# A change to a kernel

A Trainium2 kernel in raw Bass. Each change is traced through the code before it is run; then its result is given, and at the end why.

## The inputs

From the reference program:

~~~python
D_MODEL = 1024
BATCH = 1
SEQ = 1024
DEPTH = 2
DEC_BATCH = 8
DEC_SEQ = 16
PAST_LEN = 1024
CHUNK = 64
Q_BLOCK = 128
N_EVEN = (DEPTH + 1) // 2
N_ODD = DEPTH // 2
DN_ALPHA = (2.0 * DEPTH) ** 0.25
DN_BETA = (8.0 * DEPTH) ** -0.25
LN_EPS = 1e-5
NORM_EPS = 1e-6
ROPE_THETA = 500000.0
MLA_HEADS = 8
MLA_Q_LORA = 256
MLA_KV_LORA = 256
MLA_NOPE = 64
MLA_ROPE = 32
MLA_V = 64
MLA_SCALE = (MLA_NOPE + MLA_ROPE) ** -0.5
RET_HEADS = 8
RET_DK = 64
RET_DV = 64
RET_THETA = 10000.0
GLA_HEADS = 4
GLA_DK = 64
GLA_DV = 128
GLA_LOW_RANK = 16
GLA_GATE_NORM = 16.0
SWA_HEADS = 8
SWA_KV_HEADS = 2
SWA_GROUP = SWA_HEADS // SWA_KV_HEADS
SWA_HD = 64
WINDOW = 128
WINDOW_CHUNKS = WINDOW // CHUNK
SWA_ROT = SWA_HD // 4
SWA_SCALE = SWA_HD ** -0.5
D_FF = 2816
CONV_W = 3
EVEN_SIZES = (MLA_Q_LORA, MLA_KV_LORA, MLA_ROPE, RET_HEADS * RET_DK, RET_HEADS * RET_DK, RET_HEADS * RET_DV, RET_HEADS * RET_DV)
IN_EVEN = sum(EVEN_SIZES)
IN_ODD = sum(ODD_SIZES)
~~~

The reference program's inputs, by name, type and shape:

~~~text
x_prompt: float32 [1, 1024, 1024]
x_sample: float32 [8, 16, 1024]
cache_mla_ckv: float32 [1, 8, 1024, 256]
cache_mla_kpe: float32 [1, 8, 1024, 32]
state_ret: float32 [1, 8, 8, 64, 64]
state_gla: float32 [1, 8, 4, 64, 128]
cache_swa_k: float32 [1, 8, 128, 2, 64]
cache_swa_v: float32 [1, 8, 128, 2, 64]
state_ffn_conv: float32 [2, 8, 2, 5632]
w_in_even: float32 [1, 1024, 2592]
mla_q_norm: float32 [1, 256]
mla_w_uq: float32 [1, 256, 768]
mla_kv_norm: float32 [1, 256]
mla_w_ukv: float32 [1, 256, 1024]
ret_norm: float32 [1, 512]
w_out_even: float32 [1, 1024, 1024]
w_in_odd: float32 [1, 1024, 2320]
gla_w_a2: float32 [1, 16, 256]
gla_b_a: float32 [1, 256]
gla_norm: float32 [1, 512]
swa_sinks: float32 [1, 8]
w_out_odd: float32 [1, 1024, 1024]
ffn_w_up: float32 [2, 1024, 5632]
ffn_conv_w: float32 [2, 3, 5632]
ffn_conv_b: float32 [2, 5632]
ffn_w_down: float32 [2, 2816, 1024]
ln_mix_g: float32 [2, 1024]
ln_mix_b: float32 [2, 1024]
ln_ffn_g: float32 [2, 1024]
ln_ffn_b: float32 [2, 1024]
~~~

## The kernel

This version passes the check below. Parts that the changes do not touch are left out, as marked.

~~~python
from contextlib import contextmanager
import numpy as np
import concourse.bass as bass
from concourse import mybir
F = mybir.dt.float32
R = mybir.dt.float32r
ACT = mybir.ActivationFunctionType
ALU = mybir.AluOpType
AX = mybir.AxisListType
P = 128
D = 1024
KD = D // P
SEQ = 1024
TP = SEQ // P
NT = TP + 1
TOK = NT * P
NB = 8
ST = 16
# ... lines 19 to 21 left out
NORM_EPS = 1e-6
# ... lines 23 to 26 left out
FF = 2816
NJ = FF // P
GRP = 384
UW = 2 + SEQ + NB * (2 + ST)
US = 2 + SEQ
class Chain:
    def __init__(self, eng, sem):
        self.eng, self.sem, self.done, self.n, self.i, self.per = eng, sem, 0, 0, None, 0
# ... lines 35 to 40 left out
        self.done, self.n, self.per = self.done + self.n, 0, per
# ... lines 42 to 45 left out
        self.done, self.n, self.i = self.done + count * per, 0, None
class Ctx:
    def __init__(self, nc, A):
        self.nc, self.A = nc, A
    def sb(self, name, shape, dt=F):
        return self.nc.alloc_sbuf_tensor(name, shape, dt)
    def sem(self, name):
        return self.nc.alloc_semaphore(name=name)
def one(ap, i):
    return ap[bass.ds(i, 1)].squeeze(0)
class Split:
    def __init__(self, c, name, n, width, src, ring=4):
        self.c, self.n, self.width, self.src, self.ring = c, n, width, src, ring
        self.raw = c.sb(name + "_raw", [P, ring, width])
        self.hi = c.sb(name + "_hi", [P, n, width], R)
        self.lo = c.sb(name + "_lo", [P, n, width], R)
        self.ld = [c.sem(f"{name}_loaded{s}") for s in range(ring)]
        self.w_hi = c.sem(name + "_hi_done")
        self.w_split = [c.sem(f"{name}_split_{e}") for e in ("pool", "dve")]
    def load(self, sp, i=0):
        for k in range(self.n):
            sp.wait_ge(self.w_split[k % 2], i * (self.n // 2) + k // 2 + 1)
            sp.dma_start(self.raw[:, k % self.ring, :], self.src(i, k)).then_inc(self.ld[k % self.ring], 16)
    def make_hi(self, act, i=0, ks=None):
        for k in ks or range(self.n):
            act.wait_ge(self.ld[k % self.ring], i * (self.n // self.ring) * 16 + (k // self.ring + 1) * 16)
            self.c.nc.scalar.activation(self.hi[:, k, :], self.raw[:, k % self.ring, :], ACT.Copy).then_inc(self.w_hi, 1)
# ... lines 73 to 75 left out
    def make_lo(self, eng, ops, half, i=0):
        for k in range(half, self.n, 2):
            eng.wait_ge(self.w_hi, i * self.n + k + 1)
            ops.tensor_tensor(self.lo[:, k, :], self.raw[:, k % self.ring, :],
                              self.hi[:, k, :].bitcast(F), ALU.subtract).then_inc(self.w_split[half], 1)
    def wait(self, pe, k, i=0):
        pe.wait_ge(self.w_split[k % 2], i * (self.n // 2) + k // 2 + 1 + self.ring // 2)
def mm3(nc, out, a, b, first, last):
    nc.tensor.matmul(out, a[0], b[0], start=first, stop=False)
    nc.tensor.matmul(out, a[0], b[1], start=False, stop=False)
    return nc.tensor.matmul(out, a[1], b[0], start=False, stop=last)
def project_tile(c, pe, w, t, out, cols, i=0):
    for k in range(KD):
        if t == 0:
            w.wait(pe, k, i)
        xs = slice(t * P, (t + 1) * P)
        last = mm3(c.nc, out, (c.xTh[:, k, xs], c.xTl[:, k, xs]), (w.hi[:, k, cols], w.lo[:, k, cols]),
                   k == 0, k == KD - 1)
    return last
def phase_latents(c, M):
    nc, A, PS = c.nc, c.A, c.PS
    whi = c.sb("wlat_hi", [P, KD, 640], R)
    wlo = c.sb("wlat_lo", [P, KD, 640], R)
# ... lines 99 to 101 left out
    nrm = c.sb("lat_norm", [P, 512])
# ... lines 103 to 105 left out
    (xh, wh, xlo, wlp, wlv, prj, ev, tr, tev, kp, kr, rs_in, rs_out, nd, ld, outs, dch, ach, kept) = (c.sem("lat_" + n) for n in names)
# ... lines 107 to 112 left out
    def raw(k):
        return latTf[:, 640 * k:640 * (k + 1)] if k < KD - 1 else latf[:, 7 * 512:7 * 512 + 640]
# ... lines 115 to 124 left out
    with nc.Block() as block:
        @block.sync
        def _(sp):
# ... lines 128 to 141 left out
        def _(pool):
# ... lines 143 to 146 left out
        def _(pe):
            def tile(t, k):
                xs = slice(t * P, (t + 1) * P)
                return mm3(nc, PS[:, BANK[t % 3], :], (c.xTh[:, k, xs], c.xTl[:, k, xs]), (whi[:, k, 0:512], wlo[:, k, 0:512]),
                           k == 0, k == KD - 1)
            def kpe(g, k):
                xs = slice(g * GRP, (g + 1) * GRP)
# ... lines 154 to 188 left out
        def _(act):
# ... lines 190 to 221 left out
        def _(dve):
# ... lines 223 to 243 left out
            def kpe(g):
                dve.wait_ge(kp, g + 1)
                xs = slice(g * GRP, (g + 1) * GRP)
# ... lines 247 to 261 left out
def phase_mla_prompt(c, M):
    nc, A, PS = c.nc, c.A, c.PS
# ... lines 264 to 274 left out
    (wvl, wl, rl, wtl, prj, pa, pd, kcp, sc, nms, ex, inv, scl, tr, ptd, pta, pv, ow, dch) = (c.sem("mla_" + s) for s in names)
    ROWS = 96 + TP
    PAIRS = MLA_H // 2
    UNITS = PAIRS * TP * 2
    ORDER = (0, 3, 1, 4, 2, 5, 6, 7)
    EARLY = (("k", 0, 0), ("q", 0, 0), ("q", 1, 0), ("q", 0, 1), ("q", 1, 1))
    LATE = (("k", 0, 1), ("q", 0, 2), ("q", 1, 2), ("abs", 0, 0), ("abs", 1, 0))
# ... lines 282 to 284 left out
    PLAN = [(-1, 0) + p for p in EARLY + tuple(("v", 0, t) for t in range(3))] + [(p[0], 0) + p[1:] for p in FIRST]
# ... lines 286 to 307 left out
    with nc.Block() as block:
        @block.sync
        def _(sp):
            def load(r):
                h = slice(2 * r, 2 * r + 2)
                if r:
                    sp.wait_ge(pa, index(r - 1, "q", 1, 2) + 1)
                sp.dma_start(wk[:], A["w_uk"][h].rearrange("h p s n -> p s h n")).then_inc(wl, 16)
                sp.dma_start(wq[:], A["w_uq"][h].rearrange("h p s n -> p h s n")).then_inc(wl, 16)
# ... lines 317 to 334 left out
        def _(pe):
            def piece(j):
                _, r, kind, x, g = PLAN[j]
# ... lines 338 to 380 left out
            def values(p):
                r, i, _ = unit(2 * p)
# ... lines 383 to 410 left out
        def _(act):
            def piece(j):
                _, r, kind, x, g = PLAN[j]
# ... lines 414 to 438 left out
            def write_out(p):
                r, i, _ = unit(2 * p)
# ... lines 441 to 454 left out
        def _(pool):
# ... lines 456 to 460 left out
        def _(dve):
            link = Chain(dve, dch)
            def piece(j):
                _, r, kind, x, g = PLAN[j]
# ... lines 465 to 467 left out
                xs = slice(g * GRP, (g + 1) * GRP)
# ... lines 469 to 502 left out
def phase_mla_sample(c, M):
    nc, A, PS = c.nc, c.A, c.PS
# ... lines 505 to 517 left out
    (kl0, kl1, ol_, vl0, vl1, qd, sc, nms, ex, tr, pt, pv, orr, otr, otd, uv, dch) = (c.sem("ms_" + s) for s in names)
# ... lines 519 to 534 left out
    with nc.Block() as block:
        @block.gpsimd
        def _(pool):
# ... lines 538 to 544 left out
        def _(sp):
# ... lines 546 to 553 left out
        def _(pe):
# ... lines 555 to 595 left out
        def _(act):
# ... lines 597 to 612 left out
        def _(dve):
# ... lines 614 to 619 left out
            def step(b, s, now, last1, last2):
# ... lines 621 to 627 left out
                if last2:
                    dve.wait_ge(pv, b - 1)
                    dve.wait_ge(rcd, b - 1)
                    dve.wait_ge(otr, b - 1)
                    nc.vector.tensor_scalar(ol[:], PS[:, 6, 0:256], ri[:, s:s + 1], None, ALU.mult).then_inc(orr, 1)
# ... lines 633 to 637 left out
            dve.wait_ge(ol_, 16)
            prepare(0, 0)
# ... lines 640 to 646 stand in the diff
    HH = 2 if ret else 1
    W = 2 * DK + 2 * P
    w = Split(c, tag + "w", KD, W, lambda i, k: A["w_" + tag][i, k])
    qk = c.sb(tag + "_qk", [P, 3, 2 * DK])
    vz = c.sb(tag + "_v", [P, 4, HH * P])
# ... lines 652 to 669 stand in the diff
        rp = c.sb("ret_pow", [P, 2, 4 * 4])
        rG = c.sb("ret_decay", [P, 4, 2])
        blk = c.sb("ret_blocks", [P, P])
        ta = c.sb("ret_ta", [P, 4, HD])
# ... lines 674 to 679 stand in the diff
    TURNS = 4
# ... lines 681 to 687 stand in the diff
            sp.dma_start(nrm[:], A[tag + "_norm"].partition_broadcast(P)).then_inc(cl, 16)
            if ret:
# ... lines 690 to 695 left out
            for i in range(TURNS):
                if i:
                    sp.wait_ge(s0u, i)
                if ret:
                    for h in range(2):
                        sp.dma_start(S0[64 * h:64 * h + 64, :, 64 * h:64 * h + 64],
                                     A["state_ret"][:, 2 * i + h].rearrange("b k v -> k b v")).then_inc(s0l, 16)
                else:
# ... lines 704 to 709 stand in the diff
                        sp.dma_start(A["o_ret_p"][2 * i + h], S[64 * h:64 * h + 64, TP % 3, 64 * h:64 * h + 64]).then_inc(outs, 16)
                else:
                    sp.dma_start(A["o_gla_p"][i], S[:, TP % 3, :]).then_inc(outs, 16)
                sp.wait_ge(s1r, i + 1)
                if ret:
                    for h in range(2):
                        sp.dma_start(A["o_ret_s"][:, 2 * i + h].rearrange("b k v -> k b v"),
# ... lines 717 to 724 stand in the diff
            nc.gpsimd.memset(S0[:], 0.0)
            nc.gpsimd.memset(vz[:], 0.0)
            nc.gpsimd.memset(QK[:], 0.0)
            if not ret:
                nc.gpsimd.memset(Sc[:], 0.0)
            nc.gpsimd.memset(Qm[:], 0.0).then_inc(qz, 1)
            w.make_lo(pool, nc.gpsimd, 0, 0)
# ... lines 732 to 742 left out
        def _(pe):
            def project(n):
                i, t = n // NT, n % NT
                xs = slice(t * P, (t + 1) * P)
# ... lines 747 to 813 left out
        @block.scalar
        def _(act):
            def make_hi(i, ks):
                for k in ks:
                    if i:
                        if k < KD - 1:
                            act.wait_ge(cu, (KD - 1) * (i - 1) + k + 1)
# ... lines 821 to 831 stand in the diff
                nxt = s // NT + 1
                roll = s % NT == TP and nxt < TURNS
                if roll:
                    make_hi(nxt, range(4))
                if s < TILES:
                    n, i, t = s, s // NT, s % NT
                    act.wait_ge(prj, n + 1)
                    if t == 0 and i >= 2:
                        act.wait_ge(td, i - 1)
                    src = PS[:, n % 2, 2 * DK:2 * DK + P]
                    nc.scalar.activation(values(n), src.rearrange("p (h d) -> p h d", h=2) if ret else src, ACT.Copy)
                    nc.scalar.activation(sg[:, i % 2, t, :], PS[:, n % 2, 2 * DK + P:W], ACT.Silu).then_inc(vgr, 1)
                if 0 <= s - 1 < TILES:
# ... lines 845 to 851 left out
                    if ret:
                        nc.scalar.activation(QK[64:P, n % 3, 2, :], PS[64:P, 2, 0:P], ACT.Copy)
                    nc.scalar.activation(QK[0:64, n % 3, 1, :], PS[0:64, 2, 0:P], ACT.Copy).then_inc(qkT, 1)
                if roll:
                    make_hi(nxt, range(4, KD))
                if 0 <= s - 3 < TILES:
                    n, i, t = s - 3, (s - 3) // NT, (s - 3) % NT
# ... lines 859 to 866 stand in the diff
            hs = lambda ap: ap.unsqueeze(1).broadcast_to([P, 4, ap.shape[-1]])
            def make_lo(i, ks):
                for k in ks:
                    dve.wait_ge(w.w_hi, i * KD + k + 1)
                    nc.vector.tensor_tensor(w.lo[:, k, :], w.raw[:, k % w.ring, :], w.hi[:, k, :].bitcast(F),
                                            ALU.subtract).then_inc(w.w_split[1], 1)
# ... lines 873 to 889 left out
            def mask_and_state(n):
# ... lines 891 to 909 left out
                else:
                    dve.wait_ge(kv, n + 1)
                    dve.wait_ge(s0l, 16 * HH * (i + 1))
                    if i:
                        dve.wait_ge(out1, 16 * HH * i)
                    link(nc.vector.tensor_tensor(SN[:].rearrange("p b v -> p (b v)"), PS[0:DK, 6:8, :].rearrange("p b n -> p (b n)"),
                                                 S0[0:DK].rearrange("p b v -> p (b v)"), ALU.add))
                    if i + 1 < TURNS:
                        link(nc.vector.memset(S[:, 0, :], 0.0))
                        dve.sem_inc(sr, 1)
                    if ret:
                        full, g = SN[:].rearrange("p b v -> p (b v)"), rG[:, i, 1:2]
                        nc.vector.tensor_scalar(full, full, g, None, ALU.mult).then_inc(s1r, 1)
                    else:
# ... lines 924 to 955 stand in the diff
            for s in range(TILES + 2):
                nxt = s // NT + 1
                roll = s % NT == TP and nxt < TURNS
                if roll:
                    make_lo(nxt, (1, 3))
                if s < TILES:
                    rotate(s)
                if s >= 2:
                    mask_and_state(s - 2)
                if roll:
# ... lines 966 to 975 stand in the diff
    w = Split(c, "swaw", KD, W, lambda i, k: A["w_swa"][i, k])
    qk = c.sb("swa_qk", [P, 3, 320])
    v = c.sb("swa_v", [P, NT, HD + 16])
    KT = c.sb("swa_kT", [P, TOK])
# ... lines 980 to 995 left out
    (cl, ckl, cvl, prj, cu, qkr, vr, tr, qkT, sc, nms, ex, ptt, ptd, pta, pv, ow, ko, outs, ost, dch, cpy, on) = (c.sem("swa_" + s) for s in names)
    names = ("logits", "logits_kept", "logs", "gates", "sums", "sums_kept", "decay_sums", "act")
    (lg, lgk, ln, gt, su, suk, dsu, ach) = (c.sem("gate_" + s) for s in names)
    SCALE = HD ** -0.5
    ORDER = (TP,) + tuple(range(TP))
    TILES, UNITS = 2 * NT, 2 * (TP + 2)
# ... lines 1002 to 1009 left out
    def heads(m):
        return 2 if unit(m)[1] == TP else 4
# ... lines 1012 to 1015 left out
    SUMS = ((0, (0, 1)), (1, (2, 3)), (2, (4, 5)), (0, (6, 7)), (1, (8,)))
    with nc.Block() as block:
        @block.sync
        def _(sp):
# ... lines 1020 to 1051 left out
        def _(pool):
# ... lines 1053 to 1066 left out
        def _(pe):
            def project(n, ks):
                i, t = where(n)
                xs = slice(t * P, (t + 1) * P)
# ... lines 1071 to 1161 left out
            def sums(b):
                bank, tiles = SUMS[b]
# ... lines 1164 to 1208 left out
        def _(act):
            def make_hi(i, ks):
                for k in ks:
                    if i:
                        if k < KD - 1:
                            act.wait_ge(cu, k + 1)
                        else:
                            act.wait_ge(prj, NT)
                    w.make_hi(act, i, (k,))
# ... lines 1218 to 1256 left out
            eB = G.eB[:].rearrange("p t n -> p (t n)")
            eN = G.eN[:].rearrange("p t n -> p (t n)")
            def gate(s):
                if s == 12:
                    act.wait_ge(lgk, NT)
                    nc.scalar.activation(eB, eN, ACT.Abs).then_inc(ach, 1)
                if s == 13:
                    act.wait_ge(ach, 1)
                    nc.scalar.activation(eB, eB, ACT.Exp, scale=-1.0).then_inc(ach, 1)
                if s == 14:
                    act.wait_ge(ach, 2)
                    nc.scalar.activation(eB, eB, ACT.Ln, bias=1.0).then_inc(ln, 1)
# ... lines 1269 to 1293 left out
        def _(dve):
            link = Chain(dve, dch)
            hs = lambda ap: ap.unsqueeze(1).broadcast_to([P, 5, ap.shape[-1]])
            def make_lo(i, ks):
                for k in ks:
                    dve.wait_ge(w.w_hi, i * KD + k + 1)
                    nc.vector.tensor_tensor(w.lo[:, k, :], w.raw[:, k % w.ring, :], w.hi[:, k, :].bitcast(F),
                                            ALU.subtract).then_inc(w.w_split[1], 1)
# ... lines 1302 to 1357 left out
            def keep_sums(b):
                bank, tiles = SUMS[b]
# ... lines 1360 to 1391 left out
class Norm:
    def __init__(self, c, tag, gain, bias):
        self.c, self.nc, self.gain, self.bias = c, c.nc, gain, bias
        self.sts = c.sb(tag + "sts", [P, 2, 6])
        self.mv = c.sb(tag + "mv", [P, 2, 2])
        self.nb = c.sb(tag + "negmean", [P, 2])
        self.eps = c.sb(tag + "eps", [P, 1])
        names = ("eps", "stats", "std", "rstd", "normed", "scaled", "x_ready")
        self.ep, self.var, self.std, self.rs, self.nd, self.gd, self.xr = (c.sem(tag + s) for s in names)
# ... lines 1401 to 1415 left out
    def rstd(self, dve, link, t):
# ... lines 1417 to 1420 left out
        dve.sem_inc(self.rs, 1)
    def normalise(self, act, t):
        act.wait_ge(self.rs, t + 1)
        x = self.c.XM[:, t, :]
        self.nc.scalar.activation(x, x, ACT.Identity, bias=self.nb[:, t % 2:t % 2 + 1], scale=self.mv[:, t % 2, 1:2]).then_inc(self.nd, 1)
    def scale(self, pool, t):
        pool.wait_ge(self.nd, t + 1)
        x = self.c.XM[:, t, :]
        self.nc.gpsimd.tensor_tensor(x, x, self.gain, ALU.mult).then_inc(self.gd, 1)
    def add_bias(self, dve, t):
# ... lines 1431 to 1488 stand in the diff
    (cl, la, lb, ld, uh, us, dh, dsp, um, ur, c0, cvd, hl, sk, si, gr, ghd, gs, dm, ad, outs, fch, cch,
     fgl, fxt, fxh, fxlo, ys) = (c.sem(tag + s) for s in names)
    lab = (la, lb)
    LAST = NJ - 1
    ORDER0 = ((0, 0), (0, 1), (1, 0), (1, 1), (0, 2), (1, 2))
    HALVES = 2 * NT
    ADDED = HALVES * (NJ - 3)
    down_bank = lambda n: 3 + n % 5
    def ge(eng, sem, v):
        if not isinstance(v, int) or v > 0:
            eng.wait_ge(sem, v)
# ... lines 1500 to 1505 left out
    def pairs(eng, step):
        with eng.Fori(0, (NJ - 2) // 2) as r:
            step(2 * r + 1, 1)
            step(2 * r + 2, 0)
    def tile(t):
# ... lines 1511 to 1523 stand in the diff
            sp.dma_start(cw[:], A["conv_w"][layer]).then_inc(cl, 16)
            for t in range(NT):
                if t < 2:
                    sp.wait_ge(mws[t], 3)
                else:
                    sp.wait_ge(xu, t - 1)
                sp.dma_start(xin[:, t % 2, :], resid[t]).then_inc(xl[t % 2], 16)
                if t == 1:
                    for half, n in enumerate(("ln_mix_g", "ln_mix_b")):
                        sp.wait_ge(mws[half], 4)
                        sp.dma_start(mgb[:, half, :], A[n][layer].partition_broadcast(P)).then_inc(gl_, 16)
            sp.wait_ge(om, NT)
            sp.dma_start(old[:], A["conv_old"][layer]).then_inc(cl, 16)
# ... lines 1537 to 1544 left out
            sp.wait_ge(us, 2 * NJ)
            sp.dma_start(fg[:], A["ln_ffn_g"][layer].partition_broadcast(P)).then_inc(fgl, 16)
            sp.wait_ge(cvd, 2 * NJ)
            sp.wait_ge(sk, 2 * NJ)
            sp.dma_start(fb[:], A["ln_ffn_b"][layer].partition_broadcast(P)).then_inc(fgl, 16)
            sp.dma_start(A["o_conv"][layer], new[:]).then_inc(outs, 16)
            for t in range(NT):
                sp.wait_ge(fnorm.xr, t + 1)
                sp.dma_start(dst[t], XM[:, t, :]).then_inc(ys, 16)
            sp.wait_ge(outs, 16)
            sp.wait_ge(ys, 16 * NT)
# ... lines 1556 to 1564 stand in the diff
                pool.wait_ge(uh, 2 * j + ab + 1)
                nc.gpsimd.tensor_tensor(wlo[:, ab].rearrange("p k n -> p (k n)"), wraw[:, ab, :],
                                        whi[:, ab].rearrange("p k n -> p (k n)").bitcast(F), ALU.subtract).then_inc(us, 1)
            def halos(j):
                for ab in range(2):
                    ge(pool, cvd, 2 * j + ab - 1)
                    halo = u[:, ab, US:].rearrange("p (b t) -> p b t", b=NB)[:, :, 0:2]
                    nc.gpsimd.tensor_copy(halo, old[:, ab, cols(j, 16, 16)].rearrange("p (b t) -> p b t", b=NB)).then_inc(hl, 1)
            def split_down(j, par):
                pool.wait_ge(dh, j + 1)
                lo, hi = (dlz[:], dhz[:]) if par is None else (dlo[:, par, :], dhi[:, par, :])
                nc.gpsimd.tensor_tensor(lo, draw[:], hi.bitcast(F), ALU.subtract).then_inc(dsp, 1)
# ... lines 1577 to 1615 left out
            pool.wait_ge(fgl, 32)
            for t in range(NT):
                fnorm.scale(pool, t)
# ... lines 1619 to 1624 stand in the diff
                    last = nc.tensor.transpose(PS[:, k // 4, (k % 4) * P:(k % 4 + 1) * P], XM[:, t, k * P:(k + 1) * P], c.ident[:])
                last.then_inc(mt, 1)
            def x_t(t):
                pe.wait_ge(mnorm.xr, t + 1)
                if t:
                    pe.wait_ge(xlo, t)
# ... lines 1631 to 1642 stand in the diff
                for k in range(KD):
                    last = mm3(nc, PS[:, q, 0:GRP], (whi[:, ab, k, :], wlo[:, ab, k, :]), (xTh[:, k, xs], xTl[:, k, xs]),
                               k == 0, k == KD - 1)
# ... lines 1646 to 1655 left out
            def down(j, par):
                pe.wait_ge(gs, j + 1)
                pe.wait_ge(dsp, j + 1)
                for n in range(HALVES):
                    ge(pe, ad, HALVES * j + max(n - 4, 0) + 1)
                    half_down(PS[:, down_bank(n), :], (gh[:, par], gl[:, par]), (dhi[:, par], dlo[:, par]), n // 2, n % 2, True, True).then_inc(dm, 1)
            def f_t(t):
# ... lines 1663 to 1665 left out
                for k in range(KD):
                    last = nc.tensor.transpose(PS[:, 6 + k // 4, (k % 4) * P:(k % 4 + 1) * P], XM[:, t, k * P:(k + 1) * P], c.ident[:])
                last.then_inc(fxt, 1)
            def tail_bank(n, half):
                pe.wait_ge(ad, 1 + ADDED + max(n - 2, 0))
                return PS[:, 2 * (n % 3) + half, :]
            mix_t(0)
            for t in range(NT):
# ... lines 1674 to 1688 stand in the diff
                if p in (2, 3):
                    pe.wait_ge(ur, p - 1)
                if p == 4:
                    pe.wait_ge(xu, NT)
                    pe.wait_ge(xlo, NT)
# ... lines 1694 to 1731 left out
        def _(act):
# ... lines 1733 to 1763 left out
            def silu_and_hi(j, par):
# ... lines 1765 to 1768 left out
                nc.scalar.activation(hi, gf[:], ACT.Copy).then_inc(ghd, 1)
            def step(j, par):
                act.wait_ge(dm, HALVES * j - HALVES + 1)
                hi_down(j, par)
                for ab in range(2):
# ... lines 1774 to 1777 left out
                    centre_tap(j, ab, 6 * j + 3 * ab + 3)
                    if par is not None:
# ... lines 1780 to 1788 stand in the diff
                if t >= 3:
                    x_hi(t - 3)
                if t == NT - 1:
                    act.wait_ge(lh, 1)
# ... lines 1793 to 1829 left out
        def _(dve):
# ... lines 1831 to 1833 left out
            def mix_lo(t):
                dve.wait_ge(mh, t + 1)
                if AS_IS:
                    nc.vector.tensor_tensor(xTl[:, 0:AS_IS, tile(t)], by_k(XM[:, t, 0:AS_IS * P]), xTh[:, 0:AS_IS, tile(t)].bitcast(F), ALU.subtract)
                nc.vector.tensor_tensor(xTl[:, AS_IS:, tile(t)], by_k(flat(AS_IS // 4, 2)), xTh[:, AS_IS:, tile(t)].bitcast(F), ALU.subtract).then_inc(ml, 1)
            def x_lo(t):
# ... lines 1840 to 1849 stand in the diff
                if t >= 3:
                    x_lo(t - 3)
                if t >= 1:
                    mnorm.add_bias(dve, t - 1)
                dve.wait_ge(om, t + 1)
                dve.wait_ge(xl[t % 2], 16 * (t // 2 + 1))
                link(nc.vector.scalar_tensor_tensor(XM[:, t, :], xin[:, t % 2, :], ALPHA, flat(2 + 2 * (t % 2), 4 + 2 * (t % 2)), ALU.mult, ALU.add))
                dve.sem_inc(xu, 1)
# ... lines 1858 to 1868 left out
            def gate(j):
                dve.wait_ge(si, j + 1)
                dve.wait_ge(cvd, 2 * j + 2)
                ge(dve, gs, j)
                nc.vector.tensor_tensor(gf[:, 0:SEQ], cv[:, 0, 2:US], cv[:, 1, 2:US], ALU.mult)
                new_a, new_b = (cv[:, ab, US:].rearrange("p (b t) -> p b t", b=NB)[:, :, 2:] for ab in range(2))
                nc.vector.tensor_tensor(gf[:, SEQ:].rearrange("p (b t) -> p b t", b=NB), new_a, new_b, ALU.mult).then_inc(gr, 1)
            def add(j, n):
# ... lines 1877 to 1926 left out
class Bag:
    pass
def build(nc, A, mask_columns, stages=99):
    c = Ctx(nc, A)
    c.at = mask_columns
    c.xTh = c.sb("xT_hi", [P, KD, TOK], R)
    c.xTl = c.sb("xT_lo", [P, KD, TOK], R)
    c.XM = c.sb("x_or_mix", [P, NT, D])
    c.ident = c.sb("ident", [P, P])
    c.PS = nc.alloc_psum_tensor("psum", [P, 8, 512], F)
    c.masks = c.sb("masks", list(A["masks"].shape))
    def run(phase, *args):
        with nc.cleanup_on_exit():
            phase(c, *args)
    with nc.cleanup_on_exit():
# ... lines 1942 to 1944 left out
        M.T = c.sb("mla_tab", [P, TOK])
        M.ckv_s = c.sb("ckv_new", [P, 256])
        run(phase_latents, M)
        M.qabs = c.sb("q_abs", [P, 2, MLA_H, P])
        M.qpe = c.sb("q_pe", [P, MLA_H, P])
        M.wuv = c.sb("w_uv", [P, 2, 512])
        if stages > 1:
# ... lines 1952 to 1973 stand in the diff
    return np.cos(ang).astype(np.float32), np.sin(ang).astype(np.float32)
def constants():
# ... lines 1976 to 1991 left out
        parts, at = [], 0
# ... lines 1993 to 2005 left out
        for half in range(2):
# ... lines 2007 to 2016 left out
    tiles = lambda a: np.ascontiguousarray(a.reshape(NT, P, -1).transpose(1, 0, 2))
# ... lines 2018 to 2036 left out
def layout(x):
    f = {n: np.asarray(a) for n, a in x.items()}
    out = {}
    xs = np.concatenate([f["x_prompt"].reshape(SEQ, D), f["x_sample"].reshape(P, D)])
# ... lines 2041 to 2078 left out
    ck, cv = f["cache_swa_k"][0], f["cache_swa_v"][0]
# ... lines 2080 to 2088 left out
    old = f["state_ffn_conv"].reshape(2, NB * 2, 2, NJ, P)
# ... lines 2090 to 2099 left out
def returned(o):
# ... lines 2101 to 2105 left out
    for n in ("k", "v"):
        new = o["o_swa_" + n]
# ... lines 2108 to 2122 left out
    A = {n[3:]: nc.dram_tensor(n, a.shape, mybir.dt.from_np(a.dtype), kind="ExternalInput").ap() for n, a in arrays.items()}
    for n, shape in OUTPUTS.items():
        A[n] = nc.dram_tensor(n, shape, F, kind="ExternalOutput").ap()
# ... lines 2126 to 2129 left out
~~~

## The check

Each version is built for the chip and then run in the instruction-level simulator with its race detector on. The run must end, and the outputs must be finite and agree with the reference within bounds. A version can fail by a data race, a semaphore race, a deadlock, NaN or inf, wrong values, a read of memory that it has not written, or a refusal by the build. The simulator fills memory that was never written with NaN and refuses most reads of bytes that still belong to an earlier tile.

## Change 1, to the kernel above

~~~diff
--- before.py
+++ after.py
@@ -640,7 +640,30 @@
             slots(dve, step)
             dve.wait_ge(uv, 1)
             nc.vector.tensor_copy(c.XM[:, TP, 0:512], PS[:, 0, :])
-def phase_linear(c, ret, G=None):
+class MixWeights:
+    def __init__(self, c, layer, base):
+        self.c, self.layer, self.base, self.size = c, layer, base, 96256
+        tag = f"tk{layer}_"
+        self.ring = self.at(tag + "mix_wraw", 0, [P, 4, D])
+        self.w = self.at(tag + "mix_w", 16384, [P, KD, 2, 2, 512], R)
+        self.mld = [c.sem(f"{tag}mw_loaded{s}") for s in range(4)]
+        self.mwd, self.mwp, self.mwv = (c.sem(tag + n) for n in ("mw_hi", "mw_lo_pool", "mw_lo_dve"))
+    def at(self, name, offset, shape, dt=F):
+        assert offset % 32 == 0 and offset + 4 * int(np.prod(shape[1:])) <= self.size, name
+        return self.c.nc.alloc_sbuf_tensor_at(name, shape, dt, offset=self.base + offset)
+    def raw(self, k):
+        return self.ring[:, k % 4, :].rearrange("p (h n) -> p h n", h=2)
+    def load(self, sp, k):
+        if k >= 4:
+            sp.wait_ge((self.mwp, self.mwv)[k % 2], (k - 4) // 2 + 1)
+        sp.dma_start(self.ring[:, k % 4, :], self.c.A[f"w_out{self.layer}"][k]).then_inc(self.mld[k % 4], 16)
+    def make_hi(self, act, k):
+        act.wait_ge(self.mld[k % 4], 16 * (k // 4 + 1))
+        self.c.nc.scalar.activation(self.w[:, k, 0], self.raw(k), ACT.Copy).then_inc(self.mwd, 1)
+    def make_lo(self, eng, ops, k, done):
+        eng.wait_ge(self.mwd, k + 1)
+        ops.tensor_tensor(self.w[:, k, 1], self.raw(k), self.w[:, k, 0].bitcast(F), ALU.subtract).then_inc(done, 1)
+def phase_linear(c, block, ret, X, G=None):
     nc, A, PS = c.nc, c.A, c.PS
     tag = "ret" if ret else "gla"
     DK = P if ret else 64
@@ -652,18 +675,12 @@
     base = 512 if ret else 0
     def values(n):
         return vz[:, n % 4, :].rearrange("p (b d) -> p b d", d=64)[:, 0::3, :] if ret else vz[:, n % 4, :]
-    sg = c.sb(tag + "_gate", [P, 2, NT, P])
     QK = c.sb(tag + "_qkT", [P, 3, 1 + HH, P])
     PT = c.sb(tag + "_pT", [P, 2, HH, P])
-    S = c.sb(tag + "_state", [DK, 3, P])
     tS = c.sb(tag + "_kv", [DK, P])
     S0 = c.sb(tag + "_s0", [P, NB, P])
-    SN = c.sb(tag + "_s1", [DK, NB, P])
     Qm = c.sb(tag + "_qTm", [P, NB, P])
     vm = c.sb(tag + "_vm", [P, NB, P])
-    squares = c.sb(tag + "_squares", [P, NT * P])
-    st = c.sb(tag + "_stat", [P, NT * HH])
-    nrm = c.sb(tag + "_normw", [P, 512])
     if ret:
         rC = c.sb("ret_cos", [P, NT, HD])
         rS = c.sb("ret_sin", [P, NT, HD])
@@ -674,6 +691,12 @@
         tb = c.sb("ret_tb", [P, 4, HD])
     else:
         Sc = c.sb("gla_sc", [P, 2, P])
+    S = c.sb(tag + "_state", [DK, 3, P])
+    sg = c.sb(tag + "_gate", [P, 2, NT, P])
+    squares = c.sb(tag + "_squares", [P, NT * P])
+    st = c.sb(tag + "_stat", [P, NT * HH])
+    nrm = c.sb(tag + "_normw", [P, 512])
+    SN = c.sb(tag + "_s1", [DK, NB, P])
     names = ("consts", "projected", "chunk_used", "qk_ready", "vg_ready", "transposed", "qkT_ready", "scored", "pT_ready", "kv_done", "state_ready",
              "pv_done", "o_ready", "stats", "rstd", "turn_done", "vm_ready", "s0_loaded", "stored", "s1_ready", "dve", "act", "zeroed", "s0_used", "sc_ready", "s1_stored")
     (cl, prj, cu, qkr, vgr, tr, qkT, sc, ptr, kv, sr, pv, orr, sti, sto, td, vmr, s0l, outs, s1r, dch, ach, qz, s0u, scr, out1) = (c.sem(f"{tag}_{s}") for s in names)
@@ -681,7 +704,10 @@
     TILES = TURNS * NT
     tri = c.masks[:, c.at["TRI"]:c.at["TRI"] + P]
     tris = c.masks[:, c.at["TRIS"]:c.at["TRIS"] + P]
-    with nc.Block() as block:
+    EARLY, LATE = range(0, 5), range(5, NT)
+    out = Bag()
+    out.td, out.orr, out.pv, out.s1r, out.outs, out.out1, out.norms = td, orr, pv, s1r, outs, out1, TURNS + 1
+    if True:
         @block.sync
         def _(sp):
             w.load(sp, 0)
@@ -704,6 +730,11 @@
                     sp.dma_start(S0[0:DK], A["state_gla"][:, i].rearrange("b k v -> k b v")).then_inc(s0l, 16)
                 if i + 1 < TURNS:
                     w.load(sp, i + 1)
+                else:
+                    sp.wait_ge(prj, TILES)
+                    sp.wait_ge(qkr, TILES)
+                    for k in range(4):
+                        X.load(sp, k)
                 sp.wait_ge(sr, 9 * i + 9)
                 if ret:
                     for h in range(2):
@@ -717,8 +748,6 @@
                                      SN[64 * h:64 * h + 64, :, 64 * h:64 * h + 64]).then_inc(out1, 16)
                 else:
                     sp.dma_start(A["o_gla_s"][:, i].rearrange("b k v -> k b v"), SN[:]).then_inc(out1, 16)
-            sp.wait_ge(outs, 16 * HH * TURNS)
-            sp.wait_ge(out1, 16 * HH * TURNS)
         @block.gpsimd
         def _(pool):
             w.free_slots(pool)
@@ -821,11 +850,13 @@
                         else:
                             act.wait_ge(prj, 9 * i)
                     w.make_hi(act, i, (k,))
-            def finish_stats(i):
-                act.wait_ge(sti, i + 1)
-                nc.scalar.activation(st[:], st[:], ACT.Ln).then_inc(ach, 1)
-                act.wait_ge(ach, i + 1)
-                nc.scalar.activation(st[:], st[:], ACT.Exp, scale=-0.5).then_inc(sto, 1)
+            def finish_stats(part, tiles):
+                s = st[:, HH * tiles[0]:HH * (tiles[-1] + 1)]
+                act.wait_ge(sti, part + 1)
+                nc.scalar.activation(s, s, ACT.Ln).then_inc(ach, 1)
+                act.wait_ge(ach, part + 1)
+                nc.scalar.activation(s, s, ACT.Exp, scale=-0.5).then_inc(sto, 1)
+            out.finish_stats = lambda: finish_stats(TURNS, LATE)
             act.wait_ge(qz, 1)
             make_hi(0, range(KD))
             for s in range(TILES + 3):
@@ -859,8 +890,16 @@
                     act.wait_ge(pv, n + 1)
                     nc.scalar.activation(c.XM[:, t, base + P * i:base + P * (i + 1)], PS[:, 5, 0:P], ACT.Copy).then_inc(orr, 1)
                 if s >= NT + 4 and (s - 4) % NT == 0:
-                    finish_stats((s - 4) // NT - 1)
-            finish_stats(TURNS - 1)
+                    finish_stats((s - 4) // NT - 1, range(NT))
+                if s == TILES:
+                    finish_stats(TURNS - 1, EARLY)
+                if s == TILES + 1:
+                    act.wait_ge(prj, TILES)
+                    act.wait_ge(qkr, TILES)
+                    X.make_hi(act, 0)
+                if s == TILES + 2:
+                    X.make_hi(act, 1)
+                    X.make_hi(act, 2)
         @block.vector
         def _(dve):
             link = Chain(dve, dch)
@@ -924,32 +963,43 @@
                         g = G.decs[:, NB * i:NB * i + NB].unsqueeze(2).broadcast_to([DK, NB, P])
                         nc.vector.tensor_tensor(SN[:], SN[:], g, ALU.mult).then_inc(s1r, 1)
             dv = P // HH
-            stb = st[:].rearrange("p (t h) -> p t h", h=HH).unsqueeze(3).broadcast_to([P, NT, HH, dv])
-            big = squares[:].rearrange("p (t h d) -> p t h d", h=HH, d=dv)
-            def turn_out(i):
-                return c.XM[:, :, base + P * i:base + P * (i + 1)]
-            def centre(i):
-                dve.wait_ge(orr, 9 * i + 9)
-                dve.wait_ge(pv, 9 * i + 9)
-                dve.sem_inc(s0u, 1)
-                o = turn_out(i).rearrange("p t (h d) -> p t h d", h=HH)
+            def heads(tiles):
+                return st[:, HH * tiles[0]:HH * (tiles[-1] + 1)]
+            def stats_of(tiles):
+                return heads(tiles).rearrange("p (t h) -> p t h", h=HH).unsqueeze(3).broadcast_to([P, len(tiles), HH, dv])
+            def outputs_of(i, tiles):
+                return c.XM[:, tiles[0]:tiles[-1] + 1, base + P * i:base + P * (i + 1)]
+            def centre(i, tiles):
+                dve.wait_ge(orr, 9 * i + tiles[-1] + 1)
+                if i + 1 < TURNS:
+                    dve.wait_ge(pv, 9 * i + 9)
+                    dve.sem_inc(s0u, 1)
+                o = outputs_of(i, tiles).rearrange("p t (h d) -> p t h d", h=HH)
                 if ret:
-                    link(nc.vector.tensor_reduce(out=st[:], in_=o, axis=AX.X, op=ALU.add))
-                    link(nc.vector.tensor_scalar(st[:], st[:], -1.0 / dv, None, ALU.mult))
-                    link(nc.vector.tensor_tensor(o, o, stb, ALU.add))
-            def spread(i):
-                o = turn_out(i).rearrange("p t (h d) -> p t h d", h=HH)
+                    link(nc.vector.tensor_reduce(out=heads(tiles), in_=o, axis=AX.X, op=ALU.add))
+                    link(nc.vector.tensor_scalar(heads(tiles), heads(tiles), -1.0 / dv, None, ALU.mult))
+                    link(nc.vector.tensor_tensor(o, o, stats_of(tiles), ALU.add))
+            def spread(i, tiles):
+                o = outputs_of(i, tiles).rearrange("p t (h d) -> p t h d", h=HH)
+                big = squares[:, P * tiles[0]:P * (tiles[-1] + 1)].rearrange("p (t h d) -> p t h d", h=HH, d=dv)
                 link(nc.vector.tensor_tensor(big, o, o, ALU.mult))
-                link(nc.vector.tensor_reduce(out=st[:], in_=big, axis=AX.X, op=ALU.add))
-                nc.vector.tensor_scalar(st[:], st[:], 1.0 / dv, NORM_EPS, ALU.mult, ALU.add).then_inc(sti, 1)
-            def gate(i):
-                dve.wait_ge(sto, i + 1)
-                o = turn_out(i)
+                link(nc.vector.tensor_reduce(out=heads(tiles), in_=big, axis=AX.X, op=ALU.add))
+                nc.vector.tensor_scalar(heads(tiles), heads(tiles), 1.0 / dv, NORM_EPS, ALU.mult, ALU.add).then_inc(sti, 1)
+            def gate(i, tiles, part):
+                dve.wait_ge(sto, part + 1)
+                o = outputs_of(i, tiles)
                 oh = o.rearrange("p t (h d) -> p t h d", h=HH)
-                nw = nrm[:, P * i:P * (i + 1)].unsqueeze(1).broadcast_to([P, NT, P])
-                link(nc.vector.tensor_tensor(oh, oh, stb, ALU.mult))
+                nw = nrm[:, P * i:P * (i + 1)].unsqueeze(1).broadcast_to([P, len(tiles), P])
+                link(nc.vector.tensor_tensor(oh, oh, stats_of(tiles), ALU.mult))
                 link(nc.vector.tensor_tensor(o, o, nw, ALU.mult))
-                nc.vector.tensor_tensor(o, o, sg[:, i % 2], ALU.mult).then_inc(td, 1)
+                nc.vector.tensor_tensor(o, o, sg[:, i % 2, tiles[0]:tiles[-1] + 1, :], ALU.mult).then_inc(td, 1)
+            def norm_late(part):
+                if part == 0:
+                    centre(TURNS - 1, LATE)
+                    spread(TURNS - 1, LATE)
+                else:
+                    gate(TURNS - 1, LATE, TURNS)
+            out.norm_late = norm_late
             nc.vector.memset(S[:, 0, :], 0.0).then_inc(sr, 1)
             make_lo(0, range(1, KD, 2))
             dve.wait_ge(cl, 96 if ret else 16)
@@ -966,10 +1016,19 @@
                     make_lo(nxt, (5, 7))
                 if s >= NT + 3:
                     i, p = (s - 3) // NT - 1, (s - 3) % NT
-                    if p < 3:
-                        (centre, spread, gate)[p](i)
-            for part in (centre, spread, gate):
-                part(TURNS - 1)
+                    if p == 0:
+                        centre(i, range(NT))
+                    if p == 1:
+                        spread(i, range(NT))
+                    if p == 2:
+                        gate(i, range(NT), i)
+                if s == TILES - 1:
+                    centre(TURNS - 1, EARLY)
+                if s == TILES:
+                    spread(TURNS - 1, EARLY)
+                if s == TILES + 1:
+                    gate(TURNS - 1, EARLY, TURNS - 1)
+    return out
 def phase_swa(c, G):
     nc, A, PS = c.nc, c.A, c.PS
     W = 400
@@ -1431,58 +1490,46 @@
         dve.wait_ge(self.gd, t + 1)
         x = self.c.XM[:, t, :]
         self.nc.vector.tensor_tensor(x, x, self.bias, ALU.add).then_inc(self.xr, 1)
-class Overlay:
-    def __init__(self, c, name, size):
-        self.nc = c.nc
-        self.base = (c.nc.sbuf_base + 31) // 32 * 32
-        self.size = size
-        self.fence = c.sb(name + "_fence", [P, size // 4])
-    def at(self, name, offset, shape, dt=F):
-        assert offset % 32 == 0 and offset + 4 * int(np.prod(shape[1:])) <= self.size, name
-        return self.nc.alloc_sbuf_tensor_at(name, shape, dt, offset=self.base + offset)
-def phase_trunk(c, layer):
+def phase_trunk(c, block, layer, m, L):
     nc, A, PS = c.nc, c.A, c.PS
     tag = f"tk{layer}_"
     more = layer == 0
     AS_IS = 4 if layer == 0 else 0
-    m = Overlay(c, tag, 96256)
     xTh, xTl, XM = c.xTh, c.xTl, c.XM
-    mwh = m.at(tag + "mix_whi", 0, [P, 2, KD, 512], R)
-    mwl = m.at(tag + "mix_wlo", 32768, [P, 2, KD, 512], R)
-    ring = m.at(tag + "mix_wraw", 65536, [P, 4, D])
-    xin = m.at(tag + "xin", 65536, [P, 2, D])
-    mgb = m.at(tag + "mix_gb", 65536 + 8192, [P, 2, D])
-    whi = m.at(tag + "whi", 0, [P, 2, KD, P], R)
-    wlo = m.at(tag + "wlo", 8192, [P, 2, KD, P], R)
-    u = m.at(tag + "u", 16384, [P, 2, UW])
-    old = m.at(tag + "old", 25760, [P, 2, NJ * 16])
-    new = m.at(tag + "new", 28576, [P, 2, NJ * 18])
-    cv = m.at(tag + "c", 32768, [P, 2, UW])
-    gf = m.at(tag + "g", 42144, [P, TOK])
-    gh = m.at(tag + "gh", 46752, [P, 2, TOK], R)
-    dhi = m.at(tag + "dhi", 55968, [P, 2, D], R)
+    if nc.sbuf_base < m.base + m.size:
+        c.sb(tag + "fence", [P, (m.base + m.size - nc.sbuf_base + 3) // 4])
+    xin = m.at(tag + "xin", 0, [P, 2, D])
+    mgb = m.at(tag + "mix_gb", 8192, [P, 2, D])
+    cv = m.at(tag + "c", 0, [P, 2, UW])
+    gf = m.at(tag + "g", 9376, [P, TOK])
+    whi = m.at(tag + "whi", 16384, [P, 2, KD, P], R)
+    wlo = m.at(tag + "wlo", 24576, [P, 2, KD, P], R)
+    u = m.at(tag + "u", 32768, [P, 2, UW])
+    old = m.at(tag + "old", 42144, [P, 2, NJ * 16])
+    new = m.at(tag + "new", 44960, [P, 2, NJ * 18])
+    gh = m.at(tag + "gh", 48128, [P, 2, TOK], R)
+    dhi = m.at(tag + "dhi", 57344, [P, 2, D], R)
     gl = m.at(tag + "gl", 65536, [P, 2, TOK], R)
     dlo = m.at(tag + "dlo", 74752, [P, 2, D], R)
     wraw = m.at(tag + "wraw", 83200, [P, 2, D])
     draw = m.at(tag + "draw", 91392, [P, D])
     cw = m.at(tag + "cw", 95488, [P, 2, NJ * 4])
-    ghz = m.at(tag + "gh_last", 0, [P, TOK], R)
-    glz = m.at(tag + "gl_last", 4608, [P, TOK], R)
-    dhz = m.at(tag + "dhi_last", 9216, [P, D], R)
+    ghz = m.at(tag + "gh_last", 16384, [P, TOK], R)
+    glz = m.at(tag + "gl_last", 20992, [P, TOK], R)
+    dhz = m.at(tag + "dhi_last", 25600, [P, D], R)
     dlz = m.at(tag + "dlo_last", 83200, [P, D], R)
-    fg = m.at(tag + "ffn_gain", 83200 + 4096, [P, D])
-    fb = m.at(tag + "ffn_bias", 16384, [P, D])
+    fg = m.at(tag + "ffn_gain", 87296, [P, D])
+    fb = m.at(tag + "ffn_bias", 32768, [P, D])
     mnorm = Norm(c, tag + "m_", mgb[:, 0, :], mgb[:, 1, :])
     fnorm = Norm(c, tag + "f_", fg[:], fb[:])
     resid = A["x_in"] if layer == 0 else A["x1"]
     dst = A["x1"] if layer == 0 else A["o_y"]
     flat = lambda a, b: PS[:, a:b, :].rearrange("p b n -> p (b n)")
-    names = ("mw_hi", "mw_lo_pool", "mw_lo_dve", "gb_loaded", "x_used", "mix_transposed", "mixT_hi", "mixT_ready", "last_half", "projected",
+    names = ("gb_loaded", "x_used", "mix_transposed", "mixT_hi", "mixT_ready", "last_half", "projected",
              "x_transposed", "xT_hi", "xT_ready", "resid_ready", "dve")
-    (mwd, mwp, mwv, gl_, xu, mt, mh, ml, lh, om, xt, xh, xlo, xs, dch) = (c.sem(tag + s) for s in names)
-    mld = [c.sem(f"{tag}mw_loaded{s}") for s in range(4)]
+    (gl_, xu, mt, mh, ml, lh, om, xt, xh, xlo, xs, dch) = (c.sem(tag + s) for s in names)
     xl = [c.sem(f"{tag}x_loaded{s}") for s in range(2)]
-    mws = (mwp, mwv)
+    mws = (m.mwp, m.mwv)
     names = ("consts", "a_loaded", "b_loaded", "d_loaded", "up_hi", "up_split", "d_hi", "d_split", "up_done", "u_ready", "c0_ready", "conv_done",
              "halo_ready", "state_kept", "silu_done", "g_ready", "g_hi", "g_split", "down_done", "added", "stored", "fdve", "conv_link",
              "fgb_loaded", "fx_transposed", "fxT_hi", "fxT_ready", "y_stored")
@@ -1511,13 +1558,14 @@
         return slice(t * P, (t + 1) * P)
     def by_k(ap):
         return ap.rearrange("p (k n) -> p k n", n=P)
-    with nc.Block() as block:
+    if True:
         @block.sync
         def _(sp):
-            for k in range(KD):
-                if k >= 4:
-                    sp.wait_ge(mws[k % 2], (k - 4) // 2 + 1)
-                sp.dma_start(ring[:, k % 4, :], A[f"w_out{layer}"][k]).then_inc(mld[k % 4], 16)
+            for k in range(4, KD):
+                m.load(sp, k)
+            sp.wait_ge(L.td, L.norms)
+            sp.wait_ge(L.outs, 64 * (2 if layer == 0 else 1))
+            sp.wait_ge(L.out1, 64 * (2 if layer == 0 else 1))
             for ab in range(2):
                 sp.dma_start(wraw[:, ab, :], A["w_up"][layer, 0, ab]).then_inc(lab[ab], 16)
             sp.dma_start(draw[:], A["w_down"][layer, 0]).then_inc(ld, 16)
@@ -1556,9 +1604,7 @@
         @block.gpsimd
         def _(pool):
             for k in range(0, KD, 2):
-                pool.wait_ge(mwd, k + 1)
-                nc.gpsimd.tensor_tensor(mwl[:, :, k, :], ring[:, k % 4, :].rearrange("p (h n) -> p h n", h=2), mwh[:, :, k, :].bitcast(F),
-                                        ALU.subtract).then_inc(mwp, 1)
+                m.make_lo(pool, nc.gpsimd, k, m.mwp)
             for started in (ad, dm):
                 pool.sem_inc(started, 1)
             def split_up(j, ab):
@@ -1619,6 +1665,7 @@
         @block.tensor
         def _(pe):
             def mix_t(t):
+                pe.wait_ge(L.td, L.norms - 1 if t < 5 else L.norms)
                 if t:
                     pe.wait_ge(ml, t)
                 for k in range(AS_IS, KD):
@@ -1631,12 +1678,14 @@
                 for k in range(KD):
                     last = nc.tensor.transpose(PS[:, 6 + k // 4, (k % 4) * P:(k % 4 + 1) * P], XM[:, t, k * P:(k + 1) * P], c.ident[:])
                 last.then_inc(xt, 1)
+            def mix_part(t, half, k):
+                if t == 0:
+                    pe.wait_ge(mws[k % 2], k // 2 + 1)
+                return mm3(nc, PS[:, 2 + 2 * (t % 2) + half, :], (xTh[:, k, tile(t)], xTl[:, k, tile(t)]), (m.w[:, k, 0, half, :], m.w[:, k, 1, half, :]),
+                           k == 0, k == KD - 1)
             def mix(t, half):
                 for k in range(KD):
-                    if t == 0:
-                        pe.wait_ge(mws[k % 2], k // 2 + 1)
-                    last = mm3(nc, PS[:, 2 + 2 * (t % 2) + half, :], (xTh[:, k, tile(t)], xTl[:, k, tile(t)]), (mwh[:, half, k, :], mwl[:, half, k, :]),
-                               k == 0, k == KD - 1)
+                    last = mix_part(t, half, k)
                 return last
             def up_part(ab, q):
                 xs = slice(q * GRP, (q + 1) * GRP)
@@ -1674,15 +1723,25 @@
                 pe.wait_ge(ml, t + 1)
                 if t >= 2:
                     pe.wait_ge(xu, t - 1)
-                last = mix(t, 0)
-                if t + 1 < NT:
-                    mix_t(t + 1)
-                else:
+                if t == 1:
+                    pe.wait_ge(L.orr, NT * 4)
+                if t == NT - 1:
+                    break
+                mix(t, 0)
+                mix_t(t + 1)
+                mix(t, 1).then_inc(om, 1)
+                if t == 2:
+                    pe.wait_ge(L.s1r, 4)
+                if t >= 2:
+                    x_t(t - 2)
+            for k in range(KD):
+                if k == 2:
                     last.then_inc(lh, 1)
+                if k == 4:
                     x_t(t - 2)
-                mix(t, 1).then_inc(om, 1)
-                if 2 <= t < NT - 1:
-                    x_t(t - 2)
+                for half in range(2):
+                    last = mix_part(t, half, k)
+            last.then_inc(om, 1)
             for p, (ab, q) in enumerate(ORDER0):
                 if q == 0:
                     pe.wait_ge(us, ab + 1)
@@ -1780,9 +1839,15 @@
                         hi_up(j + 1, ab, 6 * j + 3 * ab + 3)
                 silu_and_hi(j, par)
             mix_hi(0)
-            for k in range(KD):
-                act.wait_ge(mld[k % 4], 16 * (k // 4 + 1))
-                nc.scalar.activation(mwh[:, :, k, :], ring[:, k % 4, :].rearrange("p (h n) -> p h n", h=2), ACT.Copy).then_inc(mwd, 1)
+            act.wait_ge(L.pv, NT * 4)
+            act.wait_ge(L.s1r, 4)
+            m.make_hi(act, 3)
+            L.finish_stats()
+            m.make_hi(act, 4)
+            m.make_hi(act, 5)
+            act.wait_ge(L.td, L.norms)
+            m.make_hi(act, 6)
+            m.make_hi(act, 7)
             for t in range(NT):
                 if t + 1 < NT:
                     mix_hi(t + 1)
@@ -1840,10 +1905,12 @@
                 dve.wait_ge(xh, t + 1)
                 nc.vector.tensor_tensor(xTl[:, :, tile(t)], by_k(flat(6, 8)), xTh[:, :, tile(t)].bitcast(F), ALU.subtract).then_inc(xlo, 1)
             mix_lo(0)
-            for k in range(1, KD, 2):
-                dve.wait_ge(mwd, k + 1)
-                nc.vector.tensor_tensor(mwl[:, :, k, :], ring[:, k % 4, :].rearrange("p (h n) -> p h n", h=2), mwh[:, :, k, :].bitcast(F),
-                                        ALU.subtract).then_inc(mwv, 1)
+            m.make_lo(dve, nc.vector, 1, m.mwv)
+            L.norm_late(0)
+            m.make_lo(dve, nc.vector, 3, m.mwv)
+            L.norm_late(1)
+            m.make_lo(dve, nc.vector, 5, m.mwv)
+            m.make_lo(dve, nc.vector, 7, m.mwv)
             for t in range(NT):
                 if t + 1 < NT:
                     mix_lo(t + 1)
@@ -1952,22 +2019,24 @@
             run(phase_mla_prompt, M)
         if stages > 2:
             run(phase_mla_sample, M)
-    if stages > 3:
-        run(phase_linear, True)
-    if stages > 4:
-        run(phase_trunk, 0)
-    if stages > 7:
-        with nc.cleanup_on_exit():
-            G = Bag()
-            G.eB = c.sb("gla_eB", [P, NT, 256])
-            G.eN = c.sb("gla_eN", [P, NT, 256])
-            G.dec = c.sb("gla_dec", [64, 96])
-            G.decs = c.sb("gla_decs", [64, 32])
-            run(phase_swa, G)
-            if stages > 8:
-                run(phase_linear, False, G)
-    if stages > 9:
-        run(phase_trunk, 1)
+    aligned = lambda: (nc.sbuf_base + 31) // 32 * 32
+    with nc.cleanup_on_exit():
+        c.sb("ret_pad", [P, max(aligned() - nc.sbuf_base, 4) // 4])
+        X = MixWeights(c, 0, aligned())
+        with nc.Block() as block:
+            phase_trunk(c, block, 0, X, phase_linear(c, block, True, X))
+    with nc.cleanup_on_exit():
+        G = Bag()
+        G.dec = c.sb("gla_dec", [64, 96])
+        G.decs = c.sb("gla_decs", [64, 32])
+        c.sb("gla_pad", [P, max(aligned() - nc.sbuf_base, 4) // 4])
+        base = aligned()
+        G.eB = c.sb("gla_eB", [P, NT, 256])
+        G.eN = c.sb("gla_eN", [P, NT, 256])
+        run(phase_swa, G)
+        X = MixWeights(c, 1, base)
+        with nc.Block() as block:
+            phase_trunk(c, block, 1, X, phase_linear(c, block, False, X, G))
 def rope_angles(pos, dim, theta):
     inv = (np.float32(1.0) / (np.float32(theta) ** (np.arange(0, dim, 2, dtype=np.float32) / np.float32(dim)))).astype(np.float32)
     ang = pos.astype(np.float32)[:, None] * inv[None, :]
~~~

### Trace

1. Hunks in order.
 a. `MixWeights` is new: ring at offset 0 (16384 bytes), `w` at 16384 (65536 bytes), semaphores `mld`, `mwd`, `mwp`, `mwv`.
 b. `phase_linear` takes `block` and `X`. `S`, `sg`, `squares`, `st`, `nrm`, `SN` move to the end of its allocations.
 c. Sync: `X.load` k=0..3 in the last turn; the closing `outs` and `out1` waits are removed.
 d. Scalar: `finish_stats` by tile range; `X.make_hi` 0..2 in steps 37 and 38.
 e. Vector: `centre`, `spread`, `gate` by range; the last turn splits into EARLY (0..4) and LATE (5..8).
 f. `phase_trunk`: `Overlay` goes and offsets move; sync waits `L.td`, `L.outs`, `L.out1`.
 g. Tensor: `L.td`, `L.orr`, `L.s1r` waits; the last tile runs k-major with `lh` after k=1.
 h. Scalar and vector trunk heads interleave weights with the late norm.
 i. `build`: one block for linear and trunk; `eB`, `eN` lie inside the overlay.

2. Layout, ret. `HD` is 64, since the swa width 400 is 320 + (HD+16). From base: raw 0–8192, hi –24576, lo –40960, qk –44032, vz –48128, QK –52736, PT –54784, tS –55296, S0 –59392, Qm –63488, vm –67584, rC and rS –72192, rp, rG, blk –72864, ta –73888, tb –74912, S –76448, sg –85664, squares –90272, st, nrm about –92400, SN about –96500. Weight block k is 16384+8192k onward, so `w[7]` is 73728–81920 and contains S.
 Layout, gla: eB and eN take 0–18432, raw –24576, hi –36864, lo –49152, qk … tS –57344, S0 –61440, Qm –65536, vm –69632, Sc –70656, S –72192, sg –81408. Here S is inside `w[6]` (65536–73728). Growth over the old ret allocation is a few hundred bytes of pad and norm tiles; the mask width is left out, so the total cannot be formed.

3. Ring loads. Do loads 0..3 overwrite live bytes? They cover raw and half of hi (ret) or eB and eN (gla). Sync waits `prj` 36 and `qkr` 36 first, and the projections already waited on both split semaphores. What gla reads from eB or eN beyond the rotate is left out. Closed on the printed lines.

4. `make_hi` 0..2 covers 16384–40960: hi, lo, raw and the eN tail. It follows `act.wait_ge(prj, TILES)` and `qkr`. Closed. `make_hi` 3..5 covers qk through vm; `pv` 36 ends the attention matmuls and `s1r` 4 follows `kv` 36 and the S0 and rG reads. Closed.

5. Statistic counts. Full turns run at vector steps 12, 21, 30 (parts 0..2); EARLY gives part 3, LATE part 4. `sti`, `sto`, `ach` waits are part+1. `td` reaches 4 after EARLY and 5 after LATE; `norms` is 5. EARLY `centre` at s=35 waits `orr` 32, which scalar gives at its step 34 (n=31). `spread` at 36 feeds scalar's `s == TILES`; `gate` at 37 waits `sto` 4. `s0u` still reaches 3, the largest visible wait. Closed.

6. Deadlock at the junction? Scalar: make_hi 0, 1, 2, then `mix_hi(0)`, which needs tensor's `mix_t(0)` with `td` 4, already posted by vector. Vector: `mix_lo(0)`, lo 1, `norm_late(0)` (`orr` 36, posts `sti` 5), lo 3 after scalar's hi 3, then `norm_late(1)` on `sto` 5. Load 4 needs `mwp` 1, load 5 `mwv` 1, load 6 `mwp` 2, load 7 `mwv` 2 (lo 3). Each comes from an earlier item. No cycle.

7. PSUM. `mix_t(0)` writes bank 1 (or 0 and 1) after `td` 4, which follows the last projection reads. `mix(0)` uses 2 and 3, last read before EARLY `gate`. t=1 uses 4 and 5 after `orr` 36; `x_t` uses 6 and 7 after `s1r` 4. In the last tile the two halves accumulate in separate banks 2 and 3, so neither start flag clears the other. Closed.

8. Trunk offsets. `whi` and `wlo` cover `w[0]` and `w[1]`; `lh` is attached to the k=1, half-1 matmul, and tensor finishes in order, so those blocks are free. xin slot 0 waits `mwp` 3 (k=4), slot 1 `mwv` 3, the gain and bias slots count 4 (k=6, 7). u ends at 42128, old 44960, new 48128, gh 57344, dhi 65536, gl 74752, dlo 82944: no overlap. `cv` and `gf` now lie over xin and `mgb`; the first centre tap is left out, but `up` from p=4 waits `xlo` 9, which follows every use of gain and bias. wraw, draw, cw touch sg, squares, nrm, SN, and sync waits `td`, `outs`, `out1` before loading them. Closed.

9. Who still uses S when `w[7]` (ret) or `w[6]` (gla) is written? The last-turn store reads it: `sp.dma_start(A["o_ret_p"][2 * i + h], S[..., TP % 3, ...]).then_inc(outs, 16)`, slot 2, bytes 75936–76448. For gla `A["o_gla_p"][i], S[:, TP % 3, :]` reads 71680–72192. The writer is scalar: `act.wait_ge(L.td, L.norms)`, `m.make_hi(act, 6)`, `m.make_hi(act, 7)`.

10. Is the store's completion ahead of that write? Its only completion signal is `outs`, and the final value is 128 (64 for gla). The printed wait for it is `sp.wait_ge(L.outs, ...)`, placed after `for k in range(4, KD): m.load(sp, k)`. Scalar waits `td`, `pv`, `s1r`, and `mld`. `td` 5 comes from the vector gate, with no store wait in the printed path. `mld[3]` at 32 comes from load 7, issued after the store, but sync had only issued the store, not waited on it. The removed `sp.wait_ge(outs, 16 * HH * TURNS)` with the old block boundary formerly did this work.

11. Does the shared sync queue supply the order? The Trainium skill's DMA page says completion is not FIFO per issuing engine and that the completion semaphore is the ordering a kernel author has. It also says that on one SDMA engine's queue a later completed descriptor implies that an earlier one has finished reading. Store (64 partitions) and load (128) would each use 16 engines, so silicon probably reads S in time. By semaphores, however, the pair is unordered: a DMA read against a scalar write to the same bytes. Correct timing would hide it in values; a detector following semaphores would report it. The suspicion stays open against the change.

12. SN for comparison: its store is covered, since the first writers of its bytes (draw and cw in layer 0, wraw and draw in layer 1) come after the `out1` wait. S is the one moved buffer whose store is not.

13. Weighing: counts, banks, offsets and the junction order close. The remaining fault is the last-turn S store against scalar's `make_hi(7)` in layer 0, met first, and `make_hi(6)` in layer 1. It is an ordering fault on every schedule unless the detector credits queue read order. The forecast is a data race on SBUF, with moderate confidence.

Verdict before the run: it fails with a data race (chance of passing: 40 in 100).

### Result

The version passed the check. It also gave the right result on a Trainium2 chip.

## Why change 1 passed

A near version failed with a data race:

~~~text
RaceCondition: Single-core race (core 0)
READ(tk0_c_7040) without proper synchronization with prior op WRITE(tk0_g_7041) which is DVE instruction #910, but this READ is only synchronized with DVE instructions through #909.
Prior Instruction I-10296 : DVE TensorTensor wait:S[tk0_conv_done]>=2 out=[dt.float32@tk0_g_7041_set:[[1152, 128], [1, 1024]]] in=[dt.float32@tk0_c_7040_set+2:[[2340, 128], [1, 1024]], dt.float32@tk0_c_7040_set+1172:[[2340, 128], [1, 1024]]] op=AluOpType.mult 
[cut]
~~~

From that version to this one:

~~~diff
--- before.py
+++ after.py
@@ -1497,17 +1497,19 @@
     AS_IS = 4 if layer == 0 else 0
     xTh, xTl, XM = c.xTh, c.xTl, c.XM
+    if nc.sbuf_base < m.base + m.size:
+        c.sb(tag + "fence", [P, (m.base + m.size - nc.sbuf_base + 3) // 4])
     xin = m.at(tag + "xin", 0, [P, 2, D])
     mgb = m.at(tag + "mix_gb", 8192, [P, 2, D])
     cv = m.at(tag + "c", 0, [P, 2, UW])
-    gf = m.at(tag + "g", 9344, [P, TOK])
+    gf = m.at(tag + "g", 9376, [P, TOK])
     whi = m.at(tag + "whi", 16384, [P, 2, KD, P], R)
     wlo = m.at(tag + "wlo", 24576, [P, 2, KD, P], R)
     u = m.at(tag + "u", 32768, [P, 2, UW])
-    old = m.at(tag + "old", 42112, [P, 2, NJ * 16])
-    new = m.at(tag + "new", 44928, [P, 2, NJ * 18])
-    gh = m.at(tag + "gh", 48096, [P, 2, TOK], R)
-    dhi = m.at(tag + "dhi", 57312, [P, 2, D], R)
-    gl = m.at(tag + "gl", 65504, [P, 2, TOK], R)
-    dlo = m.at(tag + "dlo", 74720, [P, 2, D], R)
+    old = m.at(tag + "old", 42144, [P, 2, NJ * 16])
+    new = m.at(tag + "new", 44960, [P, 2, NJ * 18])
+    gh = m.at(tag + "gh", 48128, [P, 2, TOK], R)
+    dhi = m.at(tag + "dhi", 57344, [P, 2, D], R)
+    gl = m.at(tag + "gl", 65536, [P, 2, TOK], R)
+    dlo = m.at(tag + "dlo", 74752, [P, 2, D], R)
     wraw = m.at(tag + "wraw", 83200, [P, 2, D])
     draw = m.at(tag + "draw", 91392, [P, D])
~~~

The place that broke the near version is the trunk layout. `UW` is 2 + 1024 + 8·18 = 1170, so `cv` takes 2·1170·4 = 9360 bytes from offset 0. `gf = m.at(tag + "g", 9376, [P, TOK])` clears it by 16 bytes; `u` ends at 42128, before `old` at 42144.

The near version put `gf` at 9344, so its first four floats lay on the last four of `cv[:, 1]`. The message names the writer: `gate`'s first multiply, 1024 wide, into `tk0_g`. The reader of `tk0_c` is cut; likely it is the next multiply, which reads the sample tail of `cv` with no wait. `u` and `old` overlapped equally there (not run as a named pair). The rule, two live tiles on the same bytes, comes from code and message; the replaced layout also had 9376 between `c` and `g`. The repair also adds the `fence`. By the sums of the allocations it matters only in layer 1, where they end near 92200, below 96256, and the `Norm` tiles would otherwise lie inside the overlay. The message names layer 0's tiles and does not bear on it.

The blamed store of `S` also holds. Sync issues it before load 7 (load 6 in layer 1), and `act.wait_ge(self.mld[k % 4], 16 * (k // 4 + 1))` needs that later load complete. In layer 1 the bytes of `S` lie in the lo half of `w[6]`, so their writer is the GpSimd engine's `make_lo` of k=6, which waits for scalar's `make_hi(6)` through `mwd` and so for load 6 as well. The Trainium skill's DMA page says a later completed descriptor on one engine's queue implies earlier reads finished. Both transfers, 64 and 128 partitions, use 16 engines. The simulator likely credits this.

The trace in hindsight. Steps 11 and 13 went wrong; what step 10 says of the semaphores holds. Step 11 found the rule that closes its suspicion, saw that both transfers use 16 engines, and still set it aside: "By semaphores, however, the pair is unordered". It assumed, without support, that the detector ignores queue order for reads. Load 7 is issued after the store, and `mld[3]` at 32 certifies its completion; the hazard is only a read before a write, an order that page grants. Step 13 then ranked it as a fault "on every schedule unless the detector credits queue read order", and forecast the race although that exception was the open question.

Step 8 closed the layout without adding up `cv`: it wrote that "`cv` and `gf` now lie over xin and `mgb`" and never set 9360 against 9376. That is the very gap that broke the near version. Its sums from `u` to `dlo` are right.

Step 4 says `make_hi` 3..5 covers through `vm`; in layer 0 it ends at 61440, inside `Qm`, while `w[5]` with its lo half ends at 65536, inside `vm`, and the rest of `vm` falls to `make_hi(6)` after `td`; in layer 1 all of `vm` does.

Step 9 names scalar as the writer over `S` in both layers. `make_hi` writes only the first 4096 bytes of each 8192-byte block. In layer 0 `S` (74912–76448) is in that half of `w[7]`, but in layer 1 `S` (70656–72192) is in the second half of `w[6]` (69632–73728), which `make_lo` on GpSimd writes. Step 13 repeats the slip.

To carry over. When hand-placed offsets move, add up the end of every tile against the next start, `cv` included. For a DMA read followed by a compute write, check whether the writer waits for a later load on the same queue and engines before calling the pair unordered.
